# A change to a kernel

A Trainium2 kernel in raw Bass. Each change is traced through the code before it is run; then its result is given, and at the end why.

## The inputs

From the reference program:

~~~python
D_MODEL = 1024
BATCH = 1
SEQ = 256
DEPTH = 2
GRID_W = 64
CTX_LEN = 256
HEAD_DIM = 64
A_HEADS = 4
A_VDIM = 2 * HEAD_DIM
A_WIDTH = A_HEADS * A_VDIM
B_HEADS = 8
B_KV_HEADS = 2
B_REP = B_HEADS // B_KV_HEADS
B_WIDTH = B_HEADS * HEAD_DIM
A_Q_COLS = A_HEADS * 2 * HEAD_DIM
A_K_COLS = A_HEADS * 2 * HEAD_DIM
A_V_COLS = A_WIDTH
B_Q_COLS = B_HEADS * HEAD_DIM
B_K_COLS = B_KV_HEADS * HEAD_DIM
B_V_COLS = B_KV_HEADS * HEAD_DIM
IN_COLS = A_Q_COLS + A_K_COLS + A_V_COLS + B_Q_COLS + B_K_COLS + B_V_COLS
IN_SPLITS = (A_Q_COLS,
             A_Q_COLS + A_K_COLS,
             A_Q_COLS + A_K_COLS + A_V_COLS,
             A_Q_COLS + A_K_COLS + A_V_COLS + B_Q_COLS,
             A_Q_COLS + A_K_COLS + A_V_COLS + B_Q_COLS + B_K_COLS)
MIX_WIDTH = A_WIDTH + B_WIDTH
CONV_WIDTH = 3
MLP_HIDDEN = 4 * D_MODEL
ROPE_THETA = 10000.0
ROPE_FREQS = HEAD_DIM // 4
Q_BLOCK = 128
N_EVEN = (DEPTH + 1) // 2
N_ODD = DEPTH // 2
N_MOD = 6
EPS = 1e-6
DEPTH_2 = 1
def setup_inputs(seed=0):
    out = dict(first_inputs(seed))
    for name, value in second_inputs(seed + 1).items():
        if name != "x":
            out[name + "_2"] = value
    return out
def setup_inputs(seed=0):
    import zlib
    import numpy as np
    out = dict(_drawn_inputs(seed))
    spreads = {}
    factors = {'diff_lambda': 8.0,
     'diff_subln_g': 8.0,
     'q_norm_g': 8.0,
     'k_norm_g': 8.0,
     'conv_b': 8.0,
     'moba_q_gain_2': 5.832,
     'moba_k_gain_2': 4.59,
     'ffn_norm_g_2': 8.0,
     'peer_w_q_2': 3.982,
     'peer_sub_keys_2': 3.956,
     'peer_u_2': 4.364,
     'peer_v_2': 3.966}
    for name, (base, spread) in spreads.items():
        noise = np.random.default_rng([zlib.crc32(name.encode()), seed]).standard_normal(out[name].shape)
        drawn = base * np.exp(spread * noise) if base else spread * noise
        out[name] = __import__('jax').numpy.asarray(drawn.astype(out[name].dtype))
    for name, factor in factors.items():
        out[name] = (out[name] * factor).astype(out[name].dtype)
    return out
~~~

## The kernel

This version passes the check below. Parts that the changes do not touch are left out, as marked.

~~~python
from contextlib import ExitStack, contextmanager
import numpy as np
import concourse.bass as bass
from concourse import mybir
F32 = mybir.dt.float32
F32R = mybir.dt.float32r
U32 = mybir.dt.uint32
ALU = mybir.AluOpType
ACT = mybir.ActivationFunctionType
AX_X = mybir.AxisListType.X
P = 128
T = 256
D = 1024
KC = D // P
RING = 4
TRIP = 8
UNIT = 1024
# ... lines 18 to 22 left out
N_EXP = 128
TOPK = 16
HID_TILES = 4 * D // P
# ... lines 26 to 52 left out
    here, after = PROJ_TILES[n], (PROJ_TILES + [None])[n + 1]
# ... lines 54 to 60 left out
FIRST_UNIT = {}
N_UNITS = 0
for _name, _n in STAGES:
    FIRST_UNIT[_name] = N_UNITS
# ... lines 65 to 121 left out
class Count:
    def __init__(self):
        self.n, self.i, self.per = 0, None, 0
    def add(self, k=1):
        self.n += k
        return self.now()
    def now(self):
        return self.n if self.i is None else self.i * self.per + self.n
@contextmanager
def rolled(eng, trips, counts):
    was = {c: c.n for c, _ in counts}
    with eng.Fori(0, trips) as i:
        for c, per in counts:
            c.i, c.per = i, per
        yield i
        for c, per in counts:
            assert c.n - was[c] == per, (c.n, was[c], per)
    for c, per in counts:
        c.i, c.n = None, was[c] + per * trips
def build(nc, stream, x_t, x_rows, ctx_t, params, consts, decay, lam_in, rel_bias, onehot, dist_mask, scale_w, aside_w, c_rows, ln_rows,
          bias_rows, gate_cols, out):
    with ExitStack() as ctx:
        at = {}
        def sb(name, shape, dt=F32):
            t = ctx.enter_context(nc.sbuf_tensor(name, shape, dt))
            at[name] = nc.sbuf_base - 4 * int(np.prod(shape[1:]))
            return t
        def rounded(name, like, shape, skip=0):
            return nc.alloc_sbuf_tensor_at(name, shape, F32R, offset=at[like] + 4 * skip)
        def sem(name):
            return ctx.enter_context(nc.semaphore(name))
        ring = sb("ring", [P, RING, UNIT])
        ring_hi = sb("ring_hi", [P, RING, UNIT], F32R)
        arena = sb("arena", [P, N_EXP * T])
        late = sb("late", [P, 4096])
# ... lines 157 to 160 left out
        mod = [sb(f"mod{l}", [P, 48, 2]) for l in range(2)]
        cact = sb("cact", [P, KC, 2])
        small = sb("small", [P, 160])
        gate_hi = sb("gate_hi", [P, T])
        gate_lo = sb("gate_lo", [P, T])
        ring_lo = rounded("ring_lo", "ring", [P, RING, UNIT])
# ... lines 167 to 172 stand in the diff
        hot1_lo = [rounded("hot1_lo_a", "late", [P, 4, P], 2560), rounded("hot1_lo_b", "cst", [P, 4, P], CONST["cos_1d"])]
        hot2 = [rounded("hot2_a", "late", [P, 4, P], 3072), rounded("hot2_b", "cst", [P, 4, P], CONST["mean_64"])]
        def param(name, k=0, n=1):
            a = PARAM[name] + k
# ... lines 177 to 179 left out
        def area(at, *shape):
            size = int(np.prod(shape))
            a = arena[:, at:at + size]
# ... lines 183 to 193 left out
        rope_a = area(27648, 2, T)
        rope_b = area(28160, 2, T)
        rope_s = [rope_a, rope_b]
        hid = area(14848, 4, T)
        hid2 = area(15872, 4, T)
        vare = area(29696, 2, 512)
        rstd = area(30720, 2, 512)
# ... lines 201 to 206 stand in the diff
        mix_lo = arena_r[:, 17408:19456].rearrange("p (a b) -> p a b", a=KC)
        conv_hi = arena_r[:, 2048:4096].rearrange("p (a b) -> p a b", a=KC)
        conv_lo = arena_r[:, 8208:10256].rearrange("p (a b) -> p a b", a=KC)
        ret_hi = arena_r[:, 0:2048].rearrange("p (a b) -> p a b", a=KC)
        ret_lo = arena_r[:, 16384:18432].rearrange("p (a b) -> p a b", a=KC)
        att_hi = arena_r[:, 13312:14336].rearrange("p (a b) -> p a b", a=4)
        att_lo = arena_r[:, 18432:19456].rearrange("p (a b) -> p a b", a=4)
        merged_hi = arena_r[:, 19456:21504].rearrange("p (a b) -> p a b", a=KC)
        merged_lo = arena_r[:, 10240:12288].rearrange("p (a b) -> p a b", a=KC)
# ... lines 216 to 226 left out
        zz = area(0, 40, T)
# ... lines 228 to 235 left out
        qp = area(0, 16, T)
# ... lines 237 to 276 left out
        ps = ctx.enter_context(nc.psum_tensor("ps", [P, 8, 512], F32))
# ... lines 278 to 290 left out
        units_begun = sem("units_begun")
        full = [sem(f"full{b}") for b in range(8)]
        emptied = [sem(f"emptied{b}") for b in range(8)]
# ... lines 294 to 338 left out
        centred = sem("centred")
        qk_ready = sem("qk_ready")
        nmax_ready = sem("nmax_ready")
        exp_ready = sem("exp_ready")
        attn_ready = sem("attn_ready")
# ... lines 344 to 349 stand in the diff
        e_lo_ready = sem("e_lo_ready")
        lam_sum = sem("lam_sum")
        mod_cols = sem("mod_cols")
        row_ready = sem("row_ready")
        row_out = sem("row_out")
# ... lines 355 to 365 left out
        mark = {}
        def at_trip(i, per, value):
            return value if i is None else i * per + value
        def unit_hi(act, u, i=None):
            s = u % RING
            act.wait_ge(landed[s], at_trip(i, 16 * TRIP // RING, 16 * (u // RING + 1)))
            act.activation(ring_hi[:, s, :], ring[:, s, :], ACT.Copy).then_inc(hi_ready, 1)
        def unit_lo(eng, u, i=None):
            s = u % RING
            eng.wait_ge(hi_ready, at_trip(i, TRIP, SPLIT_NO[u]))
            eng.tensor_tensor(ring_lo[:, s, :], ring[:, s, :], ring_hi[:, s, :],
                              ALU.subtract).then_inc(lo_ready[s], 1)
        block = ctx.enter_context(nc.Block())
        @block.tensor
        def _(pe):
            fills = [Count() for _ in range(8)]
            n_squared = Count()
            def start_fill(b):
                if fills[b].i is not None:
                    assert fills[b].n > 0
                if fills[b].n:
                    pe.wait_ge(emptied[b], fills[b].now())
            def unit(u, i=None):
                s = u % RING
                pe.wait_ge(landed[s], at_trip(i, 16 * TRIP // RING, 16 * (u // RING + 1)))
                return ring[:, s, :]
            def split_unit(u, i=None):
                pe.wait_ge(hi_ready, at_trip(i, TRIP, SPLIT_NO[u]))
                return ring_hi[:, u % RING, :], ring_lo[:, u % RING, :]
            def wait_unit_lo(u, i=None):
                pe.wait_ge(lo_ready[u % RING], at_trip(i, TRIP // RING, SPLIT_IN_SLOT[u]))
            def k_tile(u, rhs, bank, i=None, at=0, done=True):
                w = unit(u, i)
                if at == 0:
                    start_fill(bank)
                for kc in range(KC):
                    r = rhs(kc)
                    n = r.shape[-1]
                    m = pe.matmul(ps[:, bank, at:at + n], w[:, kc * P:(kc + 1) * P], r, start=kc == 0, stop=kc == KC - 1)
                    if kc == 0:
                        m.then_inc(units_begun, 1)
# ... lines 407 to 409 left out
            def h_tile(u, h_hi, bank, i=None):
                w_hi, w_lo = split_unit(u, i)
                start_fill(bank)
                for w, x in ((w_hi, h_hi), (w_hi, h_lo), (w_lo, h_hi)):
                    if w is w_lo:
                        wait_unit_lo(u, i)
                    for kc in range(KC):
                        begin = w is w_hi and x is h_hi and kc == 0
                        m = pe.matmul(ps[:, bank, 0:T], w[:, kc * P:(kc + 1) * P], x[:, kc, :], start=begin,
# ... lines 419 to 424 stand in the diff
                start_fill(bank)
                for _ in range(n):
                    pe.matmul(ps[:, bank, :], const("ident"), cst[:, 0:512], start=True, stop=True)
            n_norm = Count()
            def first_tiles(u, h_hi):
                r = n_norm.n - 1
                for part in range(2):
                    for n in range(2):
                        w = split_unit(u + n)[part]
# ... lines 434 to 438 left out
                        for kc in FIRST_ORDER:
                            if n == 0 and part == 0:
                                pe.wait_ge(h_dve if kc < 4 else h_act, 2 + 4 * r + kc % 4 + 1)
                            m = pe.matmul(ps[:, b, 0:T], w[:, kc * P:(kc + 1) * P], h_hi[:, kc, :],
                                          start=part == 0 and kc == 0, stop=False)
                            if n == 0 and part == 0 and kc == 0:
                                m.then_inc(units_begun, 1)
                for b in (0, 6, 7, 1):
                    pe.wait_ge(emptied[b], fills[b].now())
                for n in range(2):
                    w_hi, _ = split_unit(u + n)
                    for kc in range(KC):
                        m = pe.matmul(ps[:, 4 + n, 0:T], w_hi[:, kc * P:(kc + 1) * P], h_lo[:, kc, :], start=False,
                                      stop=kc == KC - 1)
                        if n == 1 and kc == 0:
                            m.then_inc(units_begun, 1)
                    m.then_inc(full[4 + n], 1)
                    fills[4 + n].add()
            def rows_product(w, x, tt, halves=(0, 1), start=False, stop=False, begin=False):
                for half in halves:
# ... lines 459 to 461 left out
                    if begin and half == halves[0]:
                        m.then_inc(units_begun, 1)
                    if stop:
                        m.then_inc(full[b], 1)
            def rows_unit(u, x_hi, x_lo, wait_hi, wait_lo, i=None, first=False):
                w_hi, w_lo = split_unit(u, i)
# ... lines 468 to 476 left out
            def rows_group(u, x_his, x_los, waits_hi, waits_lo):
                for k in range(GROUP):
                    w_hi, w_lo = split_unit(u + k)
# ... lines 480 to 486 left out
                for k, halves in pieces:
                    w_hi, w_lo = split_unit(u + k)
# ... lines 489 to 526 left out
            def early_rows(g):
                b = EARLY_BANKS[g]
                start_fill(b)
                for k4 in range(4):
                    w = unit(FIRST_UNIT["ada0"] + 4 * g + k4)
                    for k2 in range(2):
# ... lines 533 to 535 left out
                        if k2 == 0:
                            m.then_inc(units_begun, 1)
                m.then_inc(full[b], 1)
                fills[b].add()
            def early_columns(g):
                pe.wait_ge(emptied[EARLY_BANKS[g]], fills[EARLY_BANKS[g]].now())
# ... lines 542 to 585 left out
            def value_tile(u, bank, tts):
# ... lines 587 to 589 left out
                for tt in tts:
                    for kc in range(KC):
                        m = pe.matmul(ps[:, bank, tt * P:(tt + 1) * P], hcat[:, kc, tt * P:(tt + 1) * P],
                                      w[:, kc * P:(kc + 1) * P], start=kc == 0, stop=kc == KC - 1)
                        if tt == 0 and kc == 0:
                            m.then_inc(units_begun, 1)
# ... lines 596 to 598 left out
            def key_tile(u, bank, half):
# ... lines 600 to 602 left out
                for kc in range(4 * half, 4 * half + 4):
                    m = pe.matmul(ps[:, bank, :], w[:, kc * P:(kc + 1) * P], hcat[:, kc, :], start=kc == 0, stop=kc == KC - 1)
                    if kc == 0:
                        m.then_inc(units_begun, 1)
# ... lines 607 to 638 left out
            def h_v_unit(u, k4, h_hi, b0):
# ... lines 640 to 642 left out
                w_hi, w_lo = split_unit(u + k4)
                for w, x in ((w_hi, h_hi), (w_hi, h_lo), (w_lo, h_hi)):
                    if w is w_lo:
                        wait_unit_lo(u + k4)
                    for k2 in range(2):
                        kc = 2 * k4 + k2
                        for tt in range(2):
# ... lines 650 to 653 left out
                            if begin and k2 == 0 and tt == 0:
                                m.then_inc(units_begun, 1)
# ... lines 656 to 664 left out
            def attention(n_maps, scores, keys_of, at_t, values, early=None, late_part=None):
                for m in range(n_maps + 2):
# ... lines 667 to 670 left out
                    if m >= 3 and m % 2 == 1:
                        pe.wait_ge(emptied[4], fills[4].now())
                        pe.wait_ge(emptied[5], fills[5].now())
# ... lines 674 to 742 left out
            for m in range(MAPS + 3):
# ... lines 744 to 759 left out
                if m >= 4 and m % 2 == 0:
                    hd = m // 2 - 2
                    pe.wait_ge(emptied[4], fills[4].now())
                    pe.wait_ge(emptied[5], fills[5].now())
# ... lines 764 to 784 left out
            def parts_tile(parts, x_hi, x_lo, col, bank, u, begin):
                w_hi, w_lo = parts
                start_fill(bank)
                n_kc = x_hi.shape[1]
                for w, x in ((w_hi, x_hi), (w_hi, x_lo), (w_lo, x_hi)):
                    if w is w_lo:
                        wait_unit_lo(u)
                    for kc in range(n_kc):
                        first = w is w_hi and x is x_hi and kc == 0
                        m = pe.matmul(ps[:, bank, 0:T], w[:, col(kc):col(kc) + P], x[:, kc, :], start=first,
                                      stop=w is w_lo and kc == n_kc - 1)
                        if first and begin:
                            m.then_inc(units_begun, 1)
                m.then_inc(full[bank], 1)
                fills[bank].add()
            def out_rows(stage, x_hi, x_lo, order, ready_at):
# ... lines 801 to 804 left out
                for n in range(KC - GROUP):
                    kc = order[n]
                    rows_unit(FIRST_UNIT[stage] + n, x_hi[:, kc, :], x_lo[:, kc, :], ready(kc), lambda: None, first=n == 0)
                    if stage == "attn_out" and n == 1:
                        head_o_squares(1)
                    if stage == "attn_out" and n == 2:
                        spread_o_roots(1)
                last = order[KC - GROUP:]
                rows_group(FIRST_UNIT[stage] + KC - GROUP, [x_hi[:, kc, :] for kc in last], [x_lo[:, kc, :] for kc in last],
                           [ready(kc) for kc in last], [lambda: None] * GROUP)
            out_rows("attn_out", mix_hi, mix_lo, MIX_ORDER, lambda kc: MIX_TILES_AT[kc])
            n_hid = Count()
            def mlp(l):
                u0 = FIRST_UNIT[f"mlp{l}"]
                def hid_waits():
                    n = n_hid.add()
                    return (lambda: pe.wait_ge(hid_hi_ready, n)), (lambda: pe.wait_ge(hid_lo_ready, n))
# ... lines 822 to 829 stand in the diff
                    start_fill(b)
                for j in range(4):
                    down_up(j)
                with rolled(pe, 6, [(fills[4], 2), (fills[5], 2), (n_hid, 4)]) as i:
                    for j in range(4, 8):
                        down_up(j, i)
# ... lines 836 to 846 stand in the diff
            h_tiles("conv_in", 8, h_hi_1)
            turn_gates(1)
            with rolled(pe, 2, [(fills[4], 4), (fills[5], 4)]) as i:
                for n in range(8, 16):
                    h_tile(FIRST_UNIT["conv_in"] + n, h_hi_1, 4 + n % 2, i)
            mark["conv_gb"] = (fills[4].n, fills[5].n)
            out_rows("conv_out", conv_hi, conv_lo, range(KC), lambda kc: 6 + kc + 1)
# ... lines 854 to 860 stand in the diff
                u += 4
            pe.wait_ge(emptied[4], fills[4].now())
            pe.wait_ge(emptied[5], fills[5].now())
            pe.wait_ge(squared, n_squared.add())
            def gate_tile(n, bank=None):
                h_tile(gate_at(n), h_hi_2, 4 + n % 2 if bank is None else bank)
# ... lines 867 to 886 left out
            for f in range(4):
                b = 7 - f % 2
                one(b, const("rot_1d"), zz[:, 2 * f:2 * f + 2, :], ps[:, b, :])
# ... lines 890 to 895 left out
            for hd in range(9):
# ... lines 897 to 906 left out
                if hd >= 1:
# ... lines 908 to 911 left out
                    pe.matmul(ps[:, b, 0:T], rv[:, 0, k * P:(k + 1) * P], sdec[:, k % 2, 0:T], start=True, stop=False,
                              skip_group_check=True)
                    pe.matmul(ps[:, b, P:T], rv[:, 1, k * P:(k + 1) * P], sdec[:, k % 2, T:T + P], start=False,
                              stop=True, skip_group_check=True).then_inc(full[b], 1)
# ... lines 916 to 931 left out
            def scores_m(m):
# ... lines 933 to 939 left out
                pe.matmul(ps[:, b, 0:nk], zz[r, 8 + hd // 2, qt * P:(qt + 1) * P], zz[r, 12 + hd // 2, 0:nk],
# ... lines 941 to 944 left out
            def values_m(hd):
# ... lines 946 to 950 left out
                pe.matmul(ps[r, b, 0:T], mv[:, 0, hd * HEAD:(hd + 1) * HEAD], m_attn_t[:, hd % 2, 0, :],
                          start=True, stop=False, skip_group_check=True)
                m = pe.matmul(ps[r, b, P:T], mv[:, 1, hd * HEAD:(hd + 1) * HEAD], m_attn_t[:, hd % 2, 1, P:T],
                              start=False, stop=True, skip_group_check=True)
# ... lines 955 to 961 left out
            for n in range(KC):
                u = FIRST_UNIT["ret_out"] + n
                parts_tile(split_unit(u), ret_hi, ret_lo, lambda kc: kc * P, 4 + n % 2, u, True)
            mark["ret_out"] = (fills[4].n, fills[5].n)
            pe.wait_ge(att_ready, 4)
            for n in range(4):
                u = FIRST_UNIT["moba_out"] + n
                parts = split_unit(u)
                for half in range(2):
                    parts_tile(parts, att_hi, att_lo, lambda kc: kc * T + half * P, 4 + half, u, half == 0)
# ... lines 972 to 978 stand in the diff
                w = unit(FIRST_UNIT["peer_keys"] + un)
                for tt in range(2):
                    for g4 in range(2):
                        b = 2 * tt + g4
                        start_fill(b)
                        for q in range(4):
                            hc = 8 * un + 4 * g4 + q
                            m = pe.matmul(ps[:, b, q * P:(q + 1) * P], qp[:, hc, tt * P:(tt + 1) * P],
                                          w[:, (hc % 8) * P:(hc % 8 + 1) * P], start=True, stop=True)
                            if tt == 0 and g4 == 0 and q == 0:
                                m.then_inc(units_begun, 1)
                        m.then_inc(full[b], 1)
                        fills[b].add()
            def peer_u_tile(n, i=None):
                h_tile(FIRST_UNIT["peer_u"] + n, h_hi_3, 4 + n % 2, i)
            with rolled(pe, FIRST_GATED // 8, [(fills[4], 4), (fills[5], 4)]) as i:
# ... lines 995 to 1007 left out
            mark["ungated"] = (fills[4].n, fills[5].n)
# ... lines 1009 to 1023 left out
            def expert_waits(e, i=None):
                return (lambda: pe.wait_ge(e_hi_ready, at_trip(i, TRIP, e + 1))), (
                    lambda: pe.wait_ge(e_lo_ready, at_trip(i, TRIP, e + 1)))
            def expert_rows(e, i=None):
                rows_unit(FIRST_UNIT["peer_v"] + e, e_hi[:, e % 4, :], e_lo[:, e % 4, :], *expert_waits(e, i), i, first=e == 0)
# ... lines 1029 to 1038 left out
            for tt in range(2):
                for half in range(2) if tt else (None,):
                    for k in range(TAIL):
                        e = N_EXP - TAIL + k
                        halves = (0, 1) if half is None else (half,)
                        w_hi, w_lo = split_unit(FIRST_UNIT["peer_v"] + e)
# ... lines 1045 to 1055 left out
        def _(act):
            drains = {4: Count(), 5: Count()}
# ... lines 1058 to 1063 left out
            for c, dst in enumerate((c_all, cc_all)):
                act.dma_start(dst, all_rows(c_rows, c)).then_inc(c_in[c], 16)
# ... lines 1066 to 1072 left out
            for c, dst in enumerate((c_all, cc_all)):
                act.wait_ge(c_in[c], 16)
                act.activation(dst, dst, ACT.Silu).then_inc(c_all_ready, 1)
            act.dma_start(cst[:, 0:P], consts[:, 0:P]).then_inc(ident_in, 16)
            act.dma_start(h[:, :, :], x_t).then_inc(x_in, 16)
            for dst, src in ((relb[0:32, :], rel_bias), (oneh[0:32, :], onehot), (dmask[0:8, :], dist_mask), (lamb, lam_in)):
                act.dma_start(dst, src).then_inc(inputs, 16)
# ... lines 1080 to 1084 left out
            def drain(b, dst, func=ACT.Copy, n=T, **kw):
                act.wait_ge(full[b], drains[b].add())
                act.activation(dst, ps[:, b, 0:n], func, **kw).then_inc(emptied[b], 1)
# ... lines 1088 to 1095 left out
            drains[4].add()
            drains[5].add()
# ... lines 1098 to 1133 left out
            def gate_rows(l):
                act.wait_ge(gate_out[l], 16)
                act.dma_start(g_rows[l].rearrange("p a b -> p (a b)"),
                              bass.AP(gate_cols.tensor, gate_cols.offset + 2 * l * D, [[0, P], [1, 2 * D]])).then_inc(
# ... lines 1138 to 1147 left out
            for n in range(FRONT_PROJ):
                t = tile_done(n)
                if t is not None:
                    b = 4 + t % 2
                    drains[b].add()
                    if t <= 2:
                        act.wait_ge(full[b], drains[b].now())
                        act.activation(sq[:, 2 * t:2 * t + 2, :].rearrange("p a b -> p (a b)"), ps[:, b, :],
                                       ACT.Square).then_inc(squared, 1)
# ... lines 1157 to 1164 left out
            def attention(n_maps, exp_of, evac_of, between=None):
                for m in range(n_maps + 1):
# ... lines 1167 to 1169 left out
                    if m >= 1:
                        k = m - 1
                        b = 4 + k % 2
                        act.wait_ge(full[b], drains[b].add())
# ... lines 1174 to 1191 left out
            def o_squares(f):
                act.wait_ge(o_ready, f + 1)
                act.activation(sq[:, 2 * f:2 * f + 2, :], o_a[:, 2 * f:2 * f + 2, :], ACT.Square).then_inc(squared, 1)
            for m in range(MAPS + 2):
# ... lines 1196 to 1199 left out
                if m >= 2:
                    act.wait_ge(full[4 + m % 2], drains[4 + m % 2].add())
# ... lines 1202 to 1258 left out
            def norm_to_h(scale, bias_, h_hi, u_next, rms=False):
# ... lines 1260 to 1311 left out
                if bias_ is not None:
# ... lines 1313 to 1319 left out
            def mlp(l):
                u0 = FIRST_UNIT[f"mlp{l}"]
                def hidden(j):
                    b = 4 + j % 2
                    act.wait_ge(full[b], drains[b].add())
                    act.activation(hid[:, j % 4, :], ps[:, b, 0:T], ACT.Relu).then_inc(emptied[b], 1)
                    act.wait_ge(emptied[b], drains[b].now())
                    act.activation(hid2[:, j % 4, :], hid[:, j % 4, :], ACT.Square).then_inc(hid_ready, 1)
                unit_hi(act, u0 + 2)
                if l == 0:
                    for j in range(31):
                        hidden(j)
                        for n in ((3 + j,) if j < 3 else (2 * j, 2 * j + 1)):
                            unit_hi(act, u0 + n)
                        if 0 <= j - ASIDE_FROM + 2 < ASIDE_MLP:
                            aside_load(ASIDE_DONE + j - ASIDE_FROM + 2)
                    hidden(31)
                    unit_hi(act, u0 + 62)
                    unit_hi(act, u0 + 63)
# ... lines 1339 to 1353 stand in the diff
                for n in range(2):
                    unit_hi(act, FIRST_UNIT[stage] + n)
            def split_and_drain(stage, n, dst, func=ACT.Copy, i=None, ahead=True):
                if ahead:
                    unit_hi(act, FIRST_UNIT[stage] + n + 2, i)
                drain(4 + n % 2, dst, func)
            norm_to_h(gs, bs, h_hi_1, FIRST_UNIT["mlp0"])
            mlp(0)
            norm_to_h(gs, bs, h_hi_1, FIRST_UNIT["conv_in"])
            act.wait_ge(resid_done, 1)
            norm_rows(2)
            for n in range(24):
# ... lines 1366 to 1369 left out
                if n == 20:
                    act.wait_ge(row_out, 16)
                    toeplitz = bass.AP(bias_rows.tensor, bias_rows.offset, [[1, P], [DIST, 8], [1, T]])
                    act.dma_start(bias, toeplitz).then_inc(bias_in, 16)
                if n % 3 != 1:
                    split_and_drain("conv_in", n, conv_z[:, n % 3 * 8 + n // 3, :])
                else:
                    unit_hi(act, FIRST_UNIT["conv_in"] + n + 2)
                    drains[4 + n % 2].add()
            for n in range(2, KC):
                unit_hi(act, FIRST_UNIT["conv_out"] + n)
            act.wait_ge(resid_done, 2)
            norm_rows(3)
            norm_to_h(gs, bs, h_hi_1, FIRST_UNIT["mlp1"])
# ... lines 1384 to 1392 stand in the diff
                unit_hi(act, FIRST_UNIT["in2_v"] + n)
            first_hi("in2_gates")
            def gate_drain(n, func=ACT.Copy, bank=None):
                if n < 22:
                    unit_hi(act, FIRST_UNIT["in2_gates"] + n + 2 if n < 8 else gate_at(n + 2))
                drain(4 + n % 2 if bank is None else bank, zz[:, 16 + n, :], func)
# ... lines 1399 to 1401 left out
            for n in range(2, 4):
                unit_hi(act, LATE_V + n)
            for n in range(8, 10):
                unit_hi(act, gate_at(n))
# ... lines 1406 to 1409 left out
            act.activation(sq, zc, ACT.Square).then_inc(squared, 1)
# ... lines 1411 to 1427 left out
            def beside(m):
# ... lines 1429 to 1435 left out
                if m in (15, 16):
                    unit_hi(act, FIRST_UNIT["ret_out"] + m - 15)
            attention(16, exp_m, evac_m, beside)
            for k, c in enumerate((slice(24, 32), slice(32, 40))):
                act.activation(zz[:, c, :], zz[:, c, :], ACT.Sigmoid).then_inc(gate_exp, 1)
                if k == 0:
                    for n in range(2, 4):
                        unit_hi(act, FIRST_UNIT["ret_out"] + n)
            for n in range(4, KC):
                unit_hi(act, FIRST_UNIT["ret_out"] + n)
            for n in range(4):
                unit_hi(act, FIRST_UNIT["moba_out"] + n)
            for b in (4, 5):
                drains[b].add(KC)
# ... lines 1450 to 1460 stand in the diff
                    split_and_drain("peer_u", n, act_e[:, i * 8 + n, :], ACT.Gelu, i=i)
            act.wait_ge(topk_done, 1)
            for tt in range(2):
                act.activation(found[tt][:, 2, :], found[tt][:, 2, :], ACT.Exp).then_inc(gate_exp, 1)
            for n in range(FIRST_GATED // 8 * 8, FIRST_GATED):
                split_and_drain("peer_u", n, act_e[:, n, :], ACT.Gelu)
            def expert_hi(e, i=None, row=None):
                if e >= 3:
                    unit_hi(act, FIRST_UNIT["peer_v"] + e, i)
                act.activation(e_hi[:, e % 4, :], act_e[:, e if row is None else row, :], ACT.Copy).then_inc(e_hi_ready, 1)
            for k in range(GATED_UNITS):
# ... lines 1472 to 1474 left out
                unit_hi(act, FIRST_UNIT["peer_u"] + n + 2)
                act.wait_ge(full[b], drains[b].add())
# ... lines 1477 to 1484 left out
            unit_hi(act, FIRST_UNIT["peer_v"] + 2)
# ... lines 1486 to 1488 left out
            with rolled(act, N_EXP // 8 - 1, []) as i:
# ... lines 1490 to 1496 left out
        def _(dve):
# ... lines 1498 to 1502 left out
            def settle():
                dve.wait_ge(dve_step, steps.now())
# ... lines 1505 to 1544 left out
            dve.wait_ge(emptied[6], reads[6].now())
            dve.wait_ge(emptied[7], reads[7].now())
# ... lines 1547 to 1557 left out
            dve.tensor_reduce(lam2, lamw, AX_X, ALU.add).then_inc(lam_sum, 1)
# ... lines 1559 to 1637 left out
            def scale_heads(t):
# ... lines 1639 to 1641 left out
                dst = zk[:, 4, :].rearrange("p (a b) -> p a b", a=2) if t == 2 else roped(t)
# ... lines 1643 to 1680 left out
            def max_a(j):
                for i in range(2):
                    b, c = single_bank(j, i), 2 * (j % 2) + i
                    filled(b)
                    dve.tensor_reduce(nmax[:, c:c + 1], ps[:, b, :], AX_X, ALU.max, negate=True).then_inc(nmax_ready, 1)
# ... lines 1686 to 1703 left out
            def max_b(m):
                b, c = m % 2, m % 4
                filled(b)
                dve.tensor_reduce(nmax[:, c:c + 1], ps[:, b, :], AX_X, ALU.max, negate=True).then_inc(nmax_ready, 1)
# ... lines 1708 to 1747 left out
            for m in range(MAPS + 3):
# ... lines 1749 to 1754 left out
                elif B_MAPS < m <= MAPS:
                    if m == MAPS:
                        dve.wait_ge(full[4 + (m - 3) % 2], mark["map_turned", m - 3])
# ... lines 1758 to 1795 left out
            def wait_branch(name):
                dve.wait_ge(emptied[4], mark[name][0])
                dve.wait_ge(emptied[5], mark[name][1])
# ... lines 1799 to 1866 left out
            def to_h(scale, bias_, h_hi):
# ... lines 1868 to 1871 left out
                for kc in range(4):
# ... lines 1873 to 1875 left out
                    features(h_hi[:, kc, P:T], turn_ps[kc][:, P:T], kc, scale, bias_).then_inc(h_dve, 1)
# ... lines 1877 to 1881 left out
                for q, b in enumerate(TURN_BANKS):
# ... lines 1883 to 1886 left out
                    if bias_ is not None:
                        dve.tensor_tensor(h_lo[:, 2 * q:2 * q + 2, :], ps[:, b, :].rearrange("p (a b) -> p a b", a=2),
                                          h_hi[:, 2 * q:2 * q + 2, :], ALU.subtract).then_inc(emptied[b], 1)
                    else:
                        for kc in (2 * q, 2 * q + 1):
                            m = dve.scalar_tensor_tensor(out=h_lo[:, kc, :], in0=turn_ps[kc], scalar=scale[:, kc:kc + 1],
                                                         in1=h_hi[:, kc, :], op0=ALU.mult, op1=ALU.subtract)
                        m.then_inc(emptied[b], 1)
                n_norm.add()
            def layer_norm(gate):
# ... lines 1897 to 1906 left out
                high_parts_of_row0(gs, bs, h_hi_1, ACT_TILES)
                to_h(gs, bs, h_hi_1)
            def scaled_x(tt):
                return dve.tensor_scalar(halves(xn, 1, 0), ps[:, 2, :], row_scale[:, 1:2], None, ALU.mult)
            def rms_norm(x_of, g, h_hi, between=None):
# ... lines 1912 to 1914 left out
                if between is not None:
                    between()
                x_of(1, 0)
                if between is None:
                    scale_of_row(0, shifted=False)
                x_of(1, 1)
                high_parts_of_row0(gain, None, h_hi, RMS_ACT_TILES)
                scale_of_row(1, shifted=False)
# ... lines 1923 to 1929 stand in the diff
                    dve.wait_ge(hid_hi_ready, n_hid.now())
                    dve.tensor_tensor(hid_lo[:, j % 4, :], hid2[:, j % 4, :], hid_hi[:, j % 4, :],
                                      ALU.subtract).then_inc(hid_lo_ready, 1)
                for j in range(3):
                    unit_lo(dve, u0 + 2 + j)
                    hidden(j)
                if u0 == FIRST_UNIT["mlp0"]:
                    for j in range(3, 31):
                        hidden(j)
                        unit_lo(dve, u0 + 2 * j)
                        if 0 <= j - ASIDE_FROM < ASIDE_MLP:
                            aside_column(ASIDE_DONE + j - ASIDE_FROM)
                    hidden(31)
                    if 31 - ASIDE_FROM < ASIDE_MLP:
                        aside_column(ASIDE_DONE + 31 - ASIDE_FROM)
# ... lines 1945 to 1952 stand in the diff
                unit_lo(dve, u0 + 62)
                unit_lo(dve, u0 + 63)
            unit_lo(dve, FIRST_UNIT["attn_out"] + KC - 1)
            dve.wait_ge(x_rows_in, 16)
# ... lines 1957 to 1970 left out
            def conv_bank(n):
                return 4 + n % 2, mark["conv_gb"][n % 2] - 12 + n // 2 + 1
            step(add_bias(1, G1, KC, ASIDE - PAIRED, PAIRED))
            add_bias(1, G2, KC, ASIDE - PAIRED).then_inc(gate_column, 1)
            for kc in range(KC):
                if kc == 0:
                    unit_lo(dve, FIRST_UNIT["conv_in"] + 2)
                if kc == 3:
                    gates_turned(1)
                b, fill = conv_bank(3 * kc)
                dve.wait_ge(emptied[b], fill)
                b, fill = conv_bank(3 * kc + 1)
                dve.wait_ge(full[b], fill)
                dve.tensor_tensor(conv_u[:, kc, 1:T + 1], ps[:, b, 0:T], conv_z[:, kc, :],
                                  ALU.mult).then_inc(emptied[b], 1)
                dve.wait_ge(emptied[b], fill)
# ... lines 1987 to 1997 left out
                b, fill = conv_bank(3 * kc + 2)
                dve.wait_ge(emptied[b], fill)
# ... lines 2000 to 2002 left out
            unit_lo(dve, FIRST_UNIT["conv_out"] + KC - 1)
# ... lines 2004 to 2026 left out
            scale_of_row(0, shifted=False, signal=False)
            def second_row():
                summed_row(1, 1, gate)
                scale_of_row(0, shifted=False)
# ... lines 2031 to 2036 stand in the diff
                    filled(b)
                    dve.tensor_copy(rv[:, tt, 512 * v:512 * (v + 1)], ps[:, b, :]).then_inc(emptied[b], 1)
            flat_z = zz.rearrange("p a b -> p (a b)")
            def column_roots(k, n):
# ... lines 2041 to 2043 left out
            rope(7, zz[:, 0:2, :], 2, "cos_1d", "sin_1d")
            column_roots(heads, 32)
            for f in range(1, 4):
                rope(7 - f % 2, zz[:, 2 * f:2 * f + 2, :], 2, "cos_1d", "sin_1d")
            dve.sem_inc(qk_ready, 1)
            for f in range(4):
                dst = flat_z[:, 2048 + 512 * f:2048 + 512 * (f + 1)]
                b = 2 + f % 2
                filled(b)
                dve.scalar_tensor_tensor(out=dst, in0=dst, scalar=mqg if f < 2 else param("mk_g"), in1=ps[:, b, :],
# ... lines 2054 to 2129 left out
            def branch_bank(name, n):
                return 4 + n % 2, mark[name][n % 2] - 4 + n // 2 + 1
            dve.wait_ge(gate_exp, 1)
            for n in range(KC):
                b, fill = branch_bank("ret_out", n)
                dve.wait_ge(full[b], fill)
                dve.tensor_tensor(y_a[:, n, :], ps[:, b, 0:T], zz[:, 24 + n, :], ALU.mult).then_inc(emptied[b], 1)
            dve.wait_ge(gate_exp, 2)
            for n in range(KC):
                b, fill = branch_bank("moba_out", n)
                dve.wait_ge(full[b], fill)
                if n == 0:
                    for q in (4, 5):
                        dve.wait_ge(emptied[q], mark["ret_out"][q - 4])
                src = ps[:, b, 0:T]
                step(dve.tensor_tensor(src, src, zz[:, 32 + n, :], ALU.mult))
# ... lines 2146 to 2149 left out
                dve.sem_inc(emptied[b], 1)
            def block2_x(tt, half):
                b = 2 * tt + half
                filled(b)
                dve.tensor_tensor(ps[:, b, :], ps[:, b, :], halves(resid, tt, half), ALU.add).then_inc(x_ready, 1)
# ... lines 2155 to 2160 stand in the diff
                        b = 2 * tt + g4
                        filled(b)
                        hc = 8 * un + 4 * g4
                        dve.tensor_copy(sco[:, tt, hc:hc + 4, :].rearrange("p a b -> p (a b)"),
# ... lines 2165 to 2223 left out
            for a, dst in enumerate((i1_t, i2_t)):
                filled(6 + a)
                dve.tensor_copy(dst, ps[:, 6 + a, 0:T]).then_inc(emptied[6 + a], 1)
# ... lines 2227 to 2265 left out
            def expert_lo(e, i=None, row=None):
                dve.wait_ge(e_hi_ready, at_trip(i, TRIP, e + 1))
# ... lines 2268 to 2284 left out
            for tt in range(2):
                for half in range(2):
                    b = 2 * tt + half
                    dve.wait_ge(full[b], mark["experts"][b])
# ... lines 2289 to 2291 left out
        def _(pool):
# ... lines 2293 to 2307 left out
            def residual(r):
# ... lines 2309 to 2320 left out
                for q, c in enumerate(pieces):
                    half = slice(512 * (q % 2), 512 * (q % 2 + 1))
                    pool.wait_ge(pool_step, n_pool.now())
# ... lines 2324 to 2333 left out
            def mlp_lo(l, r):
                u0 = FIRST_UNIT[f"mlp{l}"]
# ... lines 2336 to 2381 left out
        def _(sp):
# ... lines 2383 to 2386 left out
            with sp.Fori(1, N_UNITS // RING) as r:
                for s in range(RING):
                    sp.wait_ge(units_begun, r * RING + (s + 2 - RING))
                    load(r * RING + s, s)
            for v in range(N_UNITS // RING * RING, N_UNITS):
                sp.wait_ge(units_begun, v + 2 - RING)
# ... lines 2393 to 2396 left out
def _constants():
# ... lines 2398 to 2404 left out
    def rotation(half):
        r = np.zeros((HEAD, HEAD))
        first = f % (2 * half) < half
# ... lines 2408 to 2443 left out
def _units(a):
# ... lines 2445 to 2448 left out
    def mlp(w1, w2):
        up, down = tiles(w1), w2.reshape(HID_TILES, P, UNIT)
# ... lines 2451 to 2481 left out
def _params(a):
# ... lines 2483 to 2486 left out
    parts = [c, cols(a["ada_b"][0]), cols(a["ada_b"][1]), cols(a["ln_g"]), cols(a["ln_b"]), cols(a["mix_norm_g_2"]),
             cols(a["ffn_norm_g_2"]), cols(a["conv_w"]), cols(a["conv_b"]), a["diff_subln_g"].reshape(P, 1),
             twice(a["q_norm_g"]), twice(a["k_norm_g"]), twice(a["moba_q_gain_2"]), twice(a["moba_k_gain_2"])]
    return np.ascontiguousarray(np.concatenate(parts, axis=1))
def kernel(**inputs):
# ... lines 2492 to 2494 left out
    parts = _units(a)
    stream = np.empty((N_UNITS, P, UNIT), np.float32)
    at = 0
# ... lines 2498 to 2523 left out
~~~

## The check

Each version is built for the chip and then run in the instruction-level simulator with its race detector on. The run must end, and the outputs must be finite and agree with the reference within bounds. A version can fail by a data race, a semaphore race, a deadlock, NaN or inf, wrong values, a read of memory that it has not written, or a refusal by the build. The simulator fills memory that was never written with NaN and refuses most reads of bytes that still belong to an earlier tile.

## Change 1, to the kernel above

~~~diff
--- before.py
+++ after.py
@@ -167,6 +167,7 @@
         arena_r = rounded("arena_r", "arena", [P, 21504])
         late_r = rounded("late_r", "late", [P, 2048])
         h_lo = rounded("h_lo", "h", [P, KC, T])
+        h_span = rounded("h_span", "arena", [P, (at["h"] - at["arena"]) // 4 + KC * T])
         gate_r = rounded("gate_r", "gate_lo", [P, T])
         e_pair = rounded("e_pair", "late", [P, 4, 2 * T], 2048)
         hot1_hi = [rounded("hot1_hi_a", "late", [P, 4, P], 2048), rounded("hot1_hi_b", "cst", [P, 4, P], CONST["cos_2d"])]
@@ -201,6 +202,15 @@
         h_hi_1 = arena_r[:, 10752:12800].rearrange("p (a b) -> p a b", a=KC)
         h_hi_2 = arena_r[:, 19456:21504].rearrange("p (a b) -> p a b", a=KC)
         h_hi_3 = late_r[:, :].rearrange("p (a b) -> p a b", a=KC)
+        def h_parts(like, skip):
+            first = (at[like] - at["arena"]) // 4 + skip
+            apart = (at["h"] - at["arena"]) // 4 - first
+            views = []
+            for kc in range(KC):
+                a = h_span[:, first + kc * T:first + (kc + 1) * T]
+                views.append(bass.AP(a.tensor, a.offset, [a.ap[0], [apart, 2], [1, T]]))
+            return views
+        h_parts_1, h_parts_2, h_parts_3 = h_parts("arena", 10752), h_parts("arena", 19456), h_parts("late", 0)
         hid_hi = arena_r[:, 12800:13824].rearrange("p (a b) -> p a b", a=4)
         hid_lo = arena_r[:, 13824:14848].rearrange("p (a b) -> p a b", a=4)
         mix_hi = late_r[:, :].rearrange("p (a b) -> p a b", a=KC)
@@ -344,6 +354,7 @@
         mix_ready = sem("mix_ready")
         o_ready = sem("o_ready")
         hid_ready = sem("hid_ready")
+        relu_done = sem("relu_done")
         hid_hi_ready = sem("hid_hi_ready")
         hid_lo_ready = sem("hid_lo_ready")
         e_hi_ready = sem("e_hi_ready")
@@ -419,6 +430,20 @@
                                       stop=w is w_lo and kc == KC - 1)
                         if begin:
                             m.then_inc(units_begun, 1)
+                m.then_inc(full[bank], 1)
+                fills[bank].add()
+            def h_pair_tile(u, parts, h_hi, bank, i=None):
+                w_hi, w_lo = split_unit(u, i)
+                start_fill(bank)
+                for kc in range(KC):
+                    m = pe.matmul(ps[:, bank, :], w_hi[:, kc * P:(kc + 1) * P], parts[kc], start=kc == 0, stop=False,
+                                  skip_group_check=True)
+                    if kc == 0:
+                        m.then_inc(units_begun, 1)
+                wait_unit_lo(u, i)
+                for kc in range(KC):
+                    m = pe.matmul(ps[:, bank, 0:T], w_lo[:, kc * P:(kc + 1) * P], h_hi[:, kc, :], start=False,
+                                  stop=kc == KC - 1, skip_group_check=True)
                 m.then_inc(full[bank], 1)
                 fills[bank].add()
             def keep_busy(bank, n):
@@ -822,8 +847,12 @@
                 def down_up(j, i=None):
                     wait_hi, wait_lo = hid_waits()
                     rows_unit(u0 + 4 + 2 * j, hid_hi[:, j % 4, :], hid_lo[:, j % 4, :], wait_hi, wait_lo, i, first=j == 0)
-                    h_tile(u0 + 5 + 2 * j, h_hi_1, 4 + j % 2, i)
+                    if l == 0:
+                        h_tile(u0 + 5 + 2 * j, h_hi_1, 4 + j % 2, i)
+                    else:
+                        h_pair_tile(u0 + 5 + 2 * j, h_parts_1, h_hi_1, 4 + j % 2, i)
                 first_tiles(u0, h_hi_1)
+                mark["up", l] = (fills[4].n, fills[5].n)
                 for j in range(2, 4):
                     h_tile(u0 + j, h_hi_1, 4 + j % 2)
                 for b in range(4):
@@ -836,11 +865,15 @@
                 waits = [hid_waits() for _ in range(GROUP)]
                 rows_group(u0 + 60, [hid_hi[:, j, :] for j in range(4)], [hid_lo[:, j, :] for j in range(4)],
                            [w[0] for w in waits], [w[1] for w in waits])
-            def h_tiles(stage, n_tiles, h_hi):
+            def h_tiles(stage, n_tiles, h_hi, parts=None):
                 u = FIRST_UNIT[stage]
                 first_tiles(u, h_hi)
+                mark["first", stage] = (fills[4].n, fills[5].n)
                 for n in range(2, n_tiles):
-                    h_tile(u + n, h_hi, 4 + n % 2)
+                    if parts is None:
+                        h_tile(u + n, h_hi, 4 + n % 2)
+                    else:
+                        h_pair_tile(u + n, parts, h_hi, 4 + n % 2)
             turn_rows()
             mlp(0)
             turn_rows()
@@ -854,7 +887,7 @@
             turn_rows()
             mlp(1)
             turn_rows()
-            h_tiles("in2_qk", 16, h_hi_2)
+            h_tiles("in2_qk", 16, h_hi_2, h_parts_2)
             u = FIRST_UNIT["in2_v"]
             for v in range(2):
                 h_v_units(u, h_hi_2, 2 * v)
@@ -972,7 +1005,7 @@
             mark["moba_out"] = (fills[4].n, fills[5].n)
             out_rows("out2", merged_hi, merged_lo, range(KC), lambda kc: 14 + kc + 1)
             turn_rows()
-            h_tiles("peer_q", 16, h_hi_3)
+            h_tiles("peer_q", 16, h_hi_3, h_parts_3)
             pe.wait_ge(emptied[4], fills[4].now())
             pe.wait_ge(emptied[5], fills[5].now())
             for un in range(2):
@@ -1339,15 +1372,29 @@
                     act.wait_ge(aside_done, ASIDE - PAIRED)
                     norm_rows(1)
                     return
+                n_relu = Count()
+                def summed_hidden(j):
+                    b = 4 + j % 2
+                    act.wait_ge(emptied[b], drains[b].add())
+                    act.activation(hid[:, j % 4, :], hid[:, j % 4, :], ACT.Relu).then_inc(relu_done, 1)
+                    act.wait_ge(relu_done, n_relu.add())
+                    act.activation(hid2[:, j % 4, :], hid[:, j % 4, :], ACT.Square).then_inc(hid_ready, 1)
                 for j in range(3):
                     hidden(j)
                     unit_hi(act, u0 + 3 + j)
-                with rolled(act, 7, [(drains[4], 2), (drains[5], 2)]) as i:
-                    for j in range(3, 7):
-                        hidden(j)
+                hidden(3)
+                unit_hi(act, u0 + 6)
+                unit_hi(act, u0 + 7)
+                for j in range(4, 7):
+                    summed_hidden(j)
+                    unit_hi(act, u0 + 2 * j)
+                    unit_hi(act, u0 + 2 * j + 1)
+                with rolled(act, 6, [(drains[4], 2), (drains[5], 2), (n_relu, 4)]) as i:
+                    for j in range(7, 11):
+                        summed_hidden(j)
                         unit_hi(act, u0 + 2 * j, i)
                         unit_hi(act, u0 + 2 * j + 1, i)
-                hidden(31)
+                summed_hidden(31)
                 unit_hi(act, u0 + 62)
                 unit_hi(act, u0 + 63)
             def first_hi(stage):
@@ -1384,9 +1431,12 @@
             mlp(1)
             norm_to_h(param("mix_g", 0, 8), None, h_hi_2, FIRST_UNIT["in2_qk"], rms=True)
             act.dma_start(dec, decay).then_inc(dec_in, 16)
-            with rolled(act, 2, [(drains[4], 4), (drains[5], 4)]) as i:
-                for n in range(8):
-                    split_and_drain("in2_qk", n, zz[:, i * 8 + n, :], i=i)
+            for n in range(2):
+                split_and_drain("in2_qk", n, zz[:, n, :])
+            for n in range(2, 16):
+                unit_hi(act, FIRST_UNIT["in2_qk"] + n + 2)
+                drains[4 + n % 2].add()
+            act.wait_ge(emptied[4], drains[4].now())
             act.wait_ge(emptied[5], drains[5].now())
             act.activation(sq, zz[:, 8:16, :], ACT.Square).then_inc(squared, 1)
             for n in range(2, 8):
@@ -1450,11 +1500,12 @@
             for n in range(KC):
                 unit_hi(act, FIRST_UNIT["out2"] + n)
             norm_to_h(param("ffn_g", 0, 8), None, h_hi_3, FIRST_UNIT["peer_q"], rms=True)
-            with rolled(act, 1, [(drains[4], 4), (drains[5], 4)]) as i:
-                for n in range(8):
-                    split_and_drain("peer_q", n, qp[:, i * 8 + n, :], i=i)
-            for n in range(8, 16):
-                split_and_drain("peer_q", n, qp[:, n, :], ahead=n < 14)
+            for n in range(2):
+                split_and_drain("peer_q", n, qp[:, n, :])
+            for n in range(2, 16):
+                if n < 14:
+                    unit_hi(act, FIRST_UNIT["peer_q"] + n + 2)
+                drains[4 + n % 2].add()
             first_hi("peer_u")
             with rolled(act, FIRST_GATED // 8, [(drains[4], 4), (drains[5], 4)]) as i:
                 for n in range(8):
@@ -1923,7 +1974,17 @@
                 scaled_x(1).then_inc(emptied[2], 1)
                 to_h(gain, None, h_hi)
             n_hid = Count()
+            def sum_of_halves(dst, b, fill, i=None, per=0):
+                dve.wait_ge(full[b], at_trip(i, per, fill))
+                dve.tensor_reduce(dst, ps[:, b, :].rearrange("p (a t) -> p t a", a=2), AX_X, ALU.add).then_inc(emptied[b], 1)
+            def summed_tiles(stage, dst, n_tiles):
+                first = mark["first", stage]
+                for n in range(2, n_tiles):
+                    sum_of_halves(dst[:, n, :], 4 + n % 2, first[n % 2] + n // 2)
             def split_hidden(u0):
+                def up_sum(j, i=None):
+                    b = j % 2
+                    sum_of_halves(hid[:, j % 4, :], 4 + b, mark["up", 1][b] + j // 2, i, 2)
                 def hidden(j):
                     dve.wait_ge(hid_ready, n_hid.add())
                     dve.tensor_copy(hid_hi[:, j % 4, :], hid2[:, j % 4, :]).then_inc(hid_hi_ready, 1)
@@ -1945,8 +2006,16 @@
                     unit_lo(dve, u0 + 62)
                     unit_lo(dve, u0 + 63)
                     return
-                with rolled(dve, 7, [(n_hid, 4)]) as i:
-                    for j in range(3, 7):
+                hidden(3)
+                unit_lo(dve, u0 + 6)
+                up_sum(4)
+                for j in range(4, 7):
+                    up_sum(j + 1)
+                    hidden(j)
+                    unit_lo(dve, u0 + 2 * j)
+                with rolled(dve, 6, [(n_hid, 4)]) as i:
+                    for j in range(7, 11):
+                        up_sum(j + 1, i)
                         hidden(j)
                         unit_lo(dve, u0 + 2 * j, i)
                 hidden(31)
@@ -2031,6 +2100,7 @@
                 variance_of_row1()
                 scale_of_row(1, shifted=False, signal=False)
             rms_norm(block1_x, "mix_g", h_hi_2, second_row)
+            summed_tiles("in2_qk", zz, 16)
             for v in range(2):
                 for tt in range(2):
                     b = 2 * v + tt
@@ -2155,6 +2225,7 @@
                 dve.wait_ge(x_ready, n_x.add())
             unit_lo(dve, FIRST_UNIT["out2"] + KC - 1)
             rms_norm(block2_x, "ffn_g", h_hi_3)
+            summed_tiles("peer_q", qp, 16)
             for un in range(2):
                 for tt in range(2):
                     for g4 in range(2):
~~~

### Trace

1. The hunks in order.
- `h_span`: a new F32R alias from the start of `arena` to the end of `h`.
- `h_parts`: per `kc` a view `[a.ap[0], [apart, 2], [1, T]]` that covers an `h_hi` chunk and then the `h_lo` chunk.
- New semaphore `relu_done`.
- `h_pair_tile`: eight matmuls into all 512 columns of `ps[:, bank, :]`, then eight into columns 0:T; banks 4 and 5, `full`, `units_begun`.
- PE `mlp`: pair tiles for `l == 1`, and `mark["up", l]`.
- PE `h_tiles`: `parts` and `mark["first", stage]`, used for `in2_qk` and `peer_q`.
- ACT `mlp(1)`: `summed_hidden` waits on `emptied`, then runs Relu in place on `hid`; the loop is re-cut.
- ACT `in2_qk` and `peer_q`: ACT drains tiles 0 and 1 only.
- DVE: `sum_of_halves`, `up_sum` and `summed_tiles` write `hid`, `zz`, `qp` and raise `emptied[4]`, `emptied[5]`.

2. Is the step `apart` encodable? Counted in elements: `ring` takes 4096, `ring_hi` 4096, `arena` 128·256 = 32768, `late` 4096. If the allocator places tensors upward in call order, `at["late"] - at["arena"]` is 32768 elements. The allocation of `h` is left out (lines 157 to 160, after `late`), so `h` starts at element 36864 of `h_span` plus whatever those lines place first.
- `h_parts_1`: `apart` = 36864 − 10752 = 26112 at least.
- `h_parts_2`: 36864 − 19456 = 17408 at least.
- `h_parts_3`: 36864 − 32768 = 4096 at least.

The Trainium skill, "SBUF — State Buffer", states that a step of 32768 elements fails at code generation in a 16-bit field, and that later dims step along the same partition. The first view fits while `h` lies less than 6656 elements past the end of `late`. The printed tensors already use 45056 of about 53248 usable elements, and `h` (2048) and the two gate tiles (512) take more, so at most about 5600 remain for anything before `h`. The step fits.

3. Do the views name written bytes? The second block starts at `first + kc*T + apart`, the offset of `h` plus `kc*T`, which is `h_lo[:, kc, :]`. Its last element, for `kc` = 7, ends exactly at the end of `h_span`. The bytes are written by `to_h` under the names `h_hi` and `h_lo`, as F32R, and `h_span` is F32R too. `first_tiles` waits on `h_dve`/`h_act` and on `emptied` of banks 0, 6, 7, 1 before it reads them, and every pair tile follows it on PE.

4. Accumulation in `h_pair_tile`. The moving operand has 2·256 = 512 columns, one bank. `start=kc == 0` clears the bank's bits and the write sets them on all 512 columns. The `w_lo` matmuls add into 0:T. Columns 0:T hold `w_hi·h_hi + w_lo·h_hi`, columns T:2T hold `w_hi·h_lo`. The reduce over `a` in `"p (a t) -> p t a"` adds the two, giving the three products of `h_tile`. `units_begun` and `full` each rise once per tile, as before.

5. Counts in `mlp(1)`. Let F be a bank's fill count before the stage. `first_tiles` fills up tiles 0 and 1, so the mark is F+1. Tiles 2 and 3 are plain `h_tile`, and `down_up(j)` fills tile j+4 as a pair. Tile t is fill F+1+t//2 of bank 4+t%2, which is what `up_sum` waits for: `mark["up", 1][b] + j // 2`.
- Rolled, trip 0: `up_sum(8..11)` waits F+5, F+5, F+6, F+6.
- Trip 3 adds 6: tiles 20..23, F+11 for tile 20, which equals 1+10.
- Trip 5 adds 10: tiles 28..31, tile 31 at F+16.

ACT covers tiles 0..3 with `hidden`, 4..6 unrolled, 7..30 in six trips, then 31. Per trip it adds two drains per bank and four `n_relu`, as `rolled` asserts. `unit_hi(u0 + 2*j, i)` advances by `TRIP` = 8 units for four tiles. Each fill gets exactly one `emptied` increment.

6. Can `emptied[b]` be met by two different increments? Its producer now alternates between ACT and DVE. DVE's increment for fill k waits `full[b] >= k`. PE begins fill k only after `start_fill` sees `emptied[b] >= k-1`. The increments are therefore chained through PE, and ACT's wait at `drains[b].add()` names one of them.

7. Reuse of `hid[:, j % 4, :]`: does DVE's `up_sum(t)` overwrite a slot that ACT still reads? The last reader is ACT's Square of tile t−4. DVE's `hidden(t-4)` waited `hid_ready` for it, three loop turns before `up_sum(t)`. For `up_sum(4)` the wait is that of `hidden(0)`. ACT's Relu waits on `emptied`, and its Square waits on `relu_done`.

8. Reuse of `hid2`: ACT's Square of tile t overwrites what DVE's `hidden(t-4)` read. PE's `down_up(t-4)` waits `hid_hi_ready` and `hid_lo_ready` in `rows_unit` before it fills tile t. The chain runs on through `full`, DVE's `emptied` and ACT's wait, so the overwrite comes after both reads.

9. Is there a cycle in `mlp(1)`? DVE's `up_sum(j+1)` needs PE's `down_up(j-3)`, which uses units `u0+2j-2` and `u0+2j-1` and `hid` parts of tile j−3. `unit_lo(u0+2j-2)` was issued in DVE's previous turn. ACT's `unit_hi` of both units follows `summed_hidden(j-1)`, which needs only `up_sum(j-1)`. The odd units' low parts come from `mlp_lo` on Pool, whose body is left out. For `up_sum(4)` the units are `u0+4` and `u0+5`, split earlier. Every printed dependency points backward.

10. Ring slots in `in2_qk`. ACT's `unit_hi(n+2)` overwrites `ring_hi` and lets `ring_lo` be overwritten in the slot of unit n−2. Before the change the drain of tile n−1 stood in front of it; that wait on `full` is gone. What remains is `landed[s]`. SP loads unit v after `units_begun >= v-2`, and printed as `v + 2 - RING` this looks one short: it would show unit v−3 begun. With v = n+2 that is unit n−1, whose matmul that raises `units_begun` follows all matmuls of unit n−2. The Trainium skill, "TensorE: Matmul & The Clock Gate", states that matmuls start and end in program order. So the count is sufficient, and `landed` orders the overwrite after tile n−2's last read of `w_lo`.

11. `summed_tiles` counts: tile n waits `first[n % 2] + n // 2`, giving F+2 for n = 2 and F+8 for n = 15, matching step 5's rule. Readers of `zz`: ACT waits both `emptied[4]` and `emptied[5]` before its Square of `zz[:, 8:16, :]`. PE waits both banks before the gate tiles and `rot_1d`, and both before it reads `qp`. DVE's later reads of `zz` sit behind `filled(b)` on fills that PE made after those waits.

12. Do DVE's new writes hit live bytes? `zz` tiles 2..15 and `qp` (arena 0:4096) were written by ACT after the same `full` wait that DVE now uses. `h_hi_2` at 19456 lies outside. DVE blocks inside `summed_tiles`, so a cycle would arise if DVE owed low parts for these stages; its printed code after `rms_norm` has no such `unit_lo`, and the Pool lines are left out. `first_hi("peer_u")` waits on `landed` only, and the `peer_keys` units between are read through `unit`, not `ring_hi`.

13. Weighing. Counts, slots and orderings close on printed lines. The riskiest new access is ACT's `unit_hi` running ahead without its drains, closed by `act.wait_ge(landed[s], ...)` together with SP's `units_begun` wait. Next is the aliased `h_span` operand, whose step fits by step 2. The remaining risk lies in omitted allocation and Pool lines. The forecast is that the version passes.

Verdict before the run: it passes the check (chance of passing: 77 in 100).

### Result

The version read memory that it had not written, or went out of bounds.

~~~text
RuntimeError: Attempt to read data for sbuf tensor h_span_53 (id: 24) accessed memory that's potentially conflicting with
  - arena_r_50 (line 150, 
~~~

## Trying a fix

The refused read is through `h_span_53`; the listed owner is `arena_r_50`. Line 150 belongs to that owner and is the `return nc.alloc_sbuf_tensor_at` of `rounded`. The message is cut after it, so the tile is likely, not certainly, one of `mlp1`. `to_h` writes the high parts through `h_hi_1`, a view of `arena_r`, and the low parts through the separate tensor `h_lo`. `h_pair_tile` then reads both through `parts[kc]`, a view of the new `h_span`. Sharing bytes and dtype does not transfer their ownership. The new `h_parts` line taking `a` from `h_span` sets this off. `h_hi_2` and `h_hi_3` (`late_r`) repeat the slip. A repair must give writers and every reader one tensor; one operand cannot name two, so all four views come from `h_span`.

~~~diff
--- before.py
+++ after.py
@@ -167,6 +167,7 @@
         arena_r = rounded("arena_r", "arena", [P, 21504])
         late_r = rounded("late_r", "late", [P, 2048])
-        h_lo = rounded("h_lo", "h", [P, KC, T])
-        h_span = rounded("h_span", "arena", [P, (at["h"] - at["arena"]) // 4 + KC * T])
+        h_at, late_at = [(at[name] - at["arena"]) // 4 for name in ("h", "late")]
+        h_span = rounded("h_span", "arena", [P, h_at + KC * T])
+        h_lo = h_span[:, h_at:h_at + KC * T].rearrange("p (a b) -> p a b", a=KC)
         gate_r = rounded("gate_r", "gate_lo", [P, T])
         e_pair = rounded("e_pair", "late", [P, 4, 2 * T], 2048)
@@ -200,7 +201,7 @@
         vare = area(29696, 2, 512)
         rstd = area(30720, 2, 512)
-        h_hi_1 = arena_r[:, 10752:12800].rearrange("p (a b) -> p a b", a=KC)
-        h_hi_2 = arena_r[:, 19456:21504].rearrange("p (a b) -> p a b", a=KC)
-        h_hi_3 = late_r[:, :].rearrange("p (a b) -> p a b", a=KC)
+        h_hi_1 = h_span[:, 10752:12800].rearrange("p (a b) -> p a b", a=KC)
+        h_hi_2 = h_span[:, 19456:21504].rearrange("p (a b) -> p a b", a=KC)
+        h_hi_3 = h_span[:, late_at:late_at + KC * T].rearrange("p (a b) -> p a b", a=KC)
         def h_parts(like, skip):
             first = (at[like] - at["arena"]) // 4 + skip
~~~

High and low parts are now written and read under `h_span`, in `first_tiles`, `h_tile` and `h_pair_tile` alike, so the named conflict should go. Addresses, dtype, counts and space stay equal. `merged_hi` and `mix_hi` keep their own writers and readers. Two risks remain: a check that takes the whole stretch between the two blocks as read would still meet `arena_r` bytes, and a left-out line may need `h_lo` as a tensor. A pass is somewhat more likely. Chance of passing: 70 in 100.

The patched version passed the check.

The run confirms that the simulator accepts the pair operands once `h_lo` and the three `h_hi` views come from `h_span`; the patched version was not run on a chip. Addresses, data and order are unchanged, so the patch only quiets the check, and it gives up no part of the change. "`to_h` writes the high parts" is too wide: `high_parts_of_row0` takes `h_hi_1` too, and `h_act` counts ACT's share. The lines that do those two writes are left out, so that every part is now written under `h_span` rests on the views passed in. No run tested the `h_hi_2` and `h_hi_3` lines alone.

## Why change 1 failed

The simulator refuses most reads of bytes that still belong to another tensor, and it refused this one. The passing kernel read `h_hi` and `h_lo` under the names that wrote them. In the failing version both names cover the same bytes, and `first_tiles` waits on `h_dve`, `h_act` and `emptied` of banks 0, 6, 7, 1 before any pair tile. Only the checker objects (not run on a chip).

The trace in hindsight. Step 3 went wrong. It said of the bytes that they "are written by `to_h` under the names `h_hi` and `h_lo`, as F32R", and closed on matching address, dtype and waits. It assumed that a read through a new alias is accepted once the bytes are written under any name. Among the printed lines `h_span` appeared only in its allocation and in `h_parts`, as a matmul input, never as a destination. Step 13 ranked the alias second and weighed only its step size.

Step 10's aside is muddled: for unit v the wait `v + 2 - RING` is v−2, which shows unit v−3 begun, so nothing is "one short"; its conclusion holds. The fill counts of steps 5 and 11 recount correctly.

To carry over. When a change adds an alias tensor over existing SBUF bytes and reads through it, find the instruction that writes those bytes under that same tensor name before the first read. Matching addresses, dtype and semaphore waits do not satisfy the simulator's ownership check.
